# A change to a kernel

A Trainium2 kernel in Tile. Each change is traced through the code before it is run; then its result is given, and at the end why.

## The inputs

From the reference program:

~~~python
D_MODEL = 1024
BATCH = 1
SEQ = 2048
DEPTH = 1
DEC_BATCH = 8
DEC_SEQ = 4
PAST_LEN = 8192
PAGE_SIZE = 128
HEAD_DIM = 64
N_ATT_HEADS = 8
ATT_WIDTH = N_ATT_HEADS * HEAD_DIM
ATT_SCALE = HEAD_DIM ** -0.5
DILATED_GROUPS = ((128, 1), (512, 4), (2048, 16))
WINDOW_MAX = 2048
BAND_BLOCK = 128
ROPE_THETA = 10000.0
N_RET_HEADS = 4
RET_QK_DIM = 64
RET_V_DIM = 128
RET_QK_WIDTH = N_RET_HEADS * RET_QK_DIM
RET_V_WIDTH = N_RET_HEADS * RET_V_DIM
RET_CHUNK = 128
MIX_WIDTH = RET_V_WIDTH + ATT_WIDTH
IN_WIDTHS = (RET_QK_WIDTH, RET_QK_WIDTH, RET_V_WIDTH, RET_V_WIDTH, ATT_WIDTH, ATT_WIDTH, ATT_WIDTH)
IN_WIDTH = 2 * RET_QK_WIDTH + 2 * RET_V_WIDTH + 3 * ATT_WIDTH
D_FF = -(-8 * D_MODEL // (3 * 256)) * 256
N_MOD = 6
EPS = 1e-6
kernel_name = 'hymba_retention_dilated_attn_step'
_drawn_inputs = setup_inputs
def setup_inputs(seed: int = 0) -> dict:
    key = jax.random.key(seed)
    ks = jax.random.split(key, 18)
    buf = min(WINDOW_MAX, PAST_LEN)
    def nrm(k, shape, scale):
        return jax.random.normal(k, shape, jnp.float32) * scale
    return {
        'x_prompt': nrm(ks[0], (BATCH, SEQ, D_MODEL), 1.0),
        'x_sample': nrm(ks[1], (DEC_BATCH, DEC_SEQ, D_MODEL), 1.0),
        'cache_attn_k': nrm(ks[2], (DEPTH, DEC_BATCH, buf, N_ATT_HEADS, HEAD_DIM), 1.0),
        'cache_attn_v': nrm(ks[3], (DEPTH, DEC_BATCH, buf, N_ATT_HEADS, HEAD_DIM), 1.0),
        'state_ret': nrm(ks[4], (DEPTH, DEC_BATCH, N_RET_HEADS, RET_QK_DIM, RET_V_DIM), 1.0),
        'c_prompt': nrm(ks[5], (BATCH, D_MODEL), 1.0),
        'c_sample': nrm(ks[6], (DEC_BATCH, D_MODEL), 1.0),
        'w_ada': nrm(ks[7], (DEPTH, D_MODEL, N_MOD * D_MODEL), 0.5 * D_MODEL ** -0.5),
        'b_ada': nrm(ks[8], (DEPTH, N_MOD * D_MODEL), 0.02),
        'norm1_g': 1.0 + nrm(ks[9], (DEPTH, D_MODEL), 0.02),
        'w_in': nrm(ks[10], (DEPTH, D_MODEL, IN_WIDTH), D_MODEL ** -0.5),
        'w_out': nrm(ks[11], (DEPTH, MIX_WIDTH, D_MODEL), MIX_WIDTH ** -0.5),
        'norm2_g': 1.0 + nrm(ks[12], (DEPTH, D_MODEL), 0.02),
        'w_gate': nrm(ks[13], (DEPTH, D_MODEL, D_FF), D_MODEL ** -0.5),
        'w_up': nrm(ks[14], (DEPTH, D_MODEL, D_FF), D_MODEL ** -0.5),
        'w_down': nrm(ks[15], (DEPTH, D_FF, D_MODEL), D_FF ** -0.5),
        'final_g': 1.0 + nrm(ks[16], (D_MODEL,), 0.02),
    }
def setup_inputs(seed=0):
    import zlib
    import numpy as np
    out = dict(_drawn_inputs(seed))
    spreads = {}
    factors = {'cache_attn_k': 2.982, 'norm2_g': 8.0, 'final_g': 2.853}
    for name, (base, spread) in spreads.items():
        noise = np.random.default_rng([zlib.crc32(name.encode()), seed]).standard_normal(out[name].shape)
        drawn = base * np.exp(spread * noise) if base else spread * noise
        out[name] = jnp.asarray(drawn.astype(out[name].dtype))
    for name, factor in factors.items():
        out[name] = (out[name] * factor).astype(out[name].dtype)
    return out
~~~

## The kernel

This version passes the check below. Parts that the changes do not touch are left out, as marked.

~~~python
from contextlib import ExitStack
import concourse.bass as bass
import concourse.tile as tile
from concourse import mybir
from concourse._compat import with_exitstack
F32 = mybir.dt.float32
F32R = mybir.dt.float32r
AF = mybir.ActivationFunctionType
ALU = mybir.AluOpType
PSUM = bass.MemoryType.PSUM
DRAM = bass.MemoryType.DRAM
T, DM, NS, NB, NT4 = 2048, 1024, 32, 8, 4
HD, NAH, NRH, RV = 64, 8, 4, 128
DFF, NFF = 2816, 22
EPS = 1e-6
NEG = -1.0e30
HT = 1024
# ... lines 18 to 81 left out
def hybrid_step(ctx: ExitStack, tc: tile.TileContext, i: dict, o: dict):
    nc = tc.nc
    pe, act, dve, pool, sp = nc.tensor, nc.scalar, nc.vector, nc.gpsimd, nc.sync
    def f32(ap):
        return ap.bitcast(F32)
# ... lines 87 to 101 left out
    def phase():
        s = ExitStack()
        def pools(name, bufs, space=None):
            uid[0] += 1
            kw = {"reuse_waits": "tile"} if space is None else {"space": space, "reuse_waits": "tile"}
# ... lines 107 to 162 left out
    def phase_in():
        st, P = phase()
        with st:
# ... lines 166 to 204 left out
            pieces = [(j, p) for j in range(len(jobs)) for p in range(8)]
# ... lines 206 to 212 left out
                    t = wraw.tile([128, 512], F32, tag="raw", name="raw")
                    dma(t, i["w_in"][0, p * 128:(p + 1) * 128, n * 512:(n + 1) * 512])
                    raws[j, p] = t
            def split_next(eng=None):
                if nsplit[0] < len(pieces):
# ... lines 218 to 221 left out
                    hi, lo = whls[j]
# ... lines 223 to 243 left out
            def norm1a(t):
                x = xts.pop(t)
                xn = xnp.tile([128, DM], F32, tag="xn", name="xn")
                s3 = sm.tile([128, 3], F32, tag="s3", name="s3")
                act.activation(xn, x, AF.Square, accum_out=s3[:, 0:1])
                rstd_of(s3[:, 2:3], s3[:, 0:1], DM, s3[:, 1:2])
                dve.tensor_scalar(xn, x, s3[:, 2:3], None, ALU.mult)
                xns[t] = xn
            def norm1b(t):
                xn = xns.pop(t)
                h = tp.tile([128, 8, 128], F32, tag="h", name="h")
                for g in range(2):
# ... lines 256 to 258 left out
                    for k in range(4):
                        kk = 4 * g + k
                        dve.tensor_scalar(h[:, kk], pt[:, k * 128:(k + 1) * 128], modA[0][:, kk, 0:1], modB[0][:, kk, 0:1],
                                          ALU.mult, ALU.add)
# ... lines 263 to 265 left out
                pool.tensor_tensor(hl, h, f32(hh), ALU.subtract)
                hTs[t] = (hh, hl)
            def norm_sample(x, hilo_hi, hilo_lo, which, ppool):
                s3 = sm.tile([128, 3], F32, tag="s3", name="s3")
                xsn = xnp.tile([128, DM], F32, tag="xn", name="xsn")[0:NS]
                act.activation(xsn, x, AF.Square, accum_out=s3[0:NS, 0:1])
                rstd_of(s3[0:NS, 2:3], s3[0:NS, 0:1], DM, s3[0:NS, 1:2])
                dve.tensor_scalar(xsn, x, s3[0:NS, 2:3], None, ALU.mult)
                pt = ppool.tile([128, 512], F32, tag="T", name="xsT")
                v = pt[:, 0:256].rearrange("p (k b t) -> p k b t", k=8, t=4)
                for k in range(8):
                    pe.transpose(pt[:, k * 32:(k + 1) * 32], xsn[:, k * 128:(k + 1) * 128], ident[0:NS, 0:NS])
                t = tp.tile([128, 8, 128], F32, tag="h", name="hs")
                tv = t[:, 0:2, :].rearrange("p a (b t) -> p (a b) t", t=4).rearrange("p (k b) t -> p k b t", k=8)
                for b in range(NB):
                    a_ = modA[which][:, :, 1 + b:2 + b].to_broadcast([128, 8, 4])
                    b_ = modB[which][:, :, 1 + b:2 + b].to_broadcast([128, 8, 4])
                    dve.tensor_tensor(tv[:, :, b], v[:, :, b], a_, ALU.mult)
                    dve.tensor_tensor(tv[:, :, b], tv[:, :, b], b_, ALU.add)
                tf = t[:, 0:2, :].rearrange("p a n -> p (a n)").rearrange("p (k n) -> p k n", k=8)
                act.copy(hilo_hi, tf)
                dve.tensor_tensor(hilo_lo, tf, f32(hilo_hi), ALU.subtract)
            def qk_out(t, which, z):
                hi = zhp.tile([128, 512], F32R, tag="zhi", name="zhi")
                lo = zhp.tile([128, 512], F32R, tag="zlo", name="zlo")
                act.copy(hi, z)
                pool.tensor_tensor(lo, z, f32(hi), ALU.subtract)
                return t, which, hi, lo
            def qk_T(t, which, hi, lo):
                for a, s in enumerate((hi, lo)):
# ... lines 296 to 301 left out
            def gemm(t, c, j):
                hi, lo = whls[j]
                hh, hl = hTs[t]
                ps = psz.tile([128, 512], F32, tag="z", name="z")
                for k in range(8):
                    pe.matmul(ps, hh[:, k, :], hi[:, k, :], start=(k == 0), stop=False)
                    pe.matmul(ps, hh[:, k, :], lo[:, k, :], start=False, stop=False)
                for k in range(8):
                    pe.matmul(ps, hl[:, k, :], hi[:, k, :], start=False, stop=(k == 7))
                return ps
            def evac(t, c, ps):
                r0 = t * 128
                if c in (0, 3, 4):
                    tab = tabs.pop((t, c))
# ... lines 316 to 319 left out
                elif c == 1:
# ... lines 321 to 323 left out
                elif c == 2:
# ... lines 325 to 327 left out
                elif c in (3, 4):
# ... lines 329 to 333 left out
                else:
# ... lines 335 to 340 left out
                    pool.tensor_tensor(v[:, :, 0:64], zv, f32(v[:, :, 64:128]), ALU.subtract)
# ... lines 342 to 348 left out
            def sample_chunk(c, j):
                hi, lo = whls[j]
                ps = psz.tile([128, 512], F32, tag="z", name="zsps")
                for w_i, w in enumerate((hi, lo)):
# ... lines 353 to 355 left out
                s = zp.tile([128, 512], F32, tag="z", name="zs")[0:NS]
                act.copy(s, ps[32:64, :])
                dve.tensor_tensor(s, ps[0:32, :], s, ALU.add)
                if c in (0, 3, 4):
                    rotate(s, s, rots[:, 1 if c else 0].rearrange("p (o a) v d -> p o a v d", o=1), max(0, c - 2), rp, NS, "s")
                elif c == 2:
# ... lines 362 to 372 left out
            for a in range(2):
                vst.append(one.tile([128, NAH, 128], F32R, name=f"vst{a}"))
# ... lines 375 to 395 left out
            for j, (hf, c) in enumerate(jobs):
                for s in range(8):
                    t = hf * 8 + s
                    load_next()
                    tn, cn = (t + 1, c) if s < 7 else (hf * 8, c + 1) if c < 5 else (8, 0)
                    if cn in (0, 3, 4) and not (hf == 1 and c == 5 and s == 7):
                        load_tab(tn, cn)
                    if hf == 0 and c == 0:
# ... lines 404 to 411 left out
                    if len(pend) > 1 or pend and c == 5:
                        qk_T(*pend.pop(0))
                    e = evac(t, c, ps)
                    if e:
                        pend.append(e)
                    if hf == 0 and (c == 4 and s >= 5 or c == 5 and s < 5):
                        load_x(s + 3 if c == 4 else 11 + s)
                    if hf == 0 and c == 4 and s == 7:
                        norm1a(8)
                    if hf == 0 and c == 5:
# ... lines 422 to 425 left out
                if hf == 0:
                    if c == 0:
                        xs = xp.tile([128, DM], F32, tag="x", name="xs")[0:NS]
# ... lines 429 to 431 left out
                whls.pop(j)
            while pend:
                qk_T(*pend.pop(0))
            settle()
    def attention():
        st, P = phase()
        with st:
# ... lines 439 to 459 left out
            def load_qk(h):
# ... lines 461 to 465 left out
                r = slice(h * 64, h * 64 + 64)
# ... lines 467 to 485 left out
            for b in range(4):
                for j in range(2):
                    groups.append([unit(4, b, 2 * j + e) for e in range(2)])
                for j in range(2):
                    groups.append([unit(1, 4 * b + 2 * j + e) for e in range(2)])
            NG = len(groups)
            def row_max(h, gi):
# ... lines 493 to 496 left out
                for step, t0, prev, _, _, mc in groups[gi]:
# ... lines 498 to 501 left out
                    kc = slice(k0, k0 + (n - 1) * step + 1, step)
                    qc = slice(t0, t0 + 127 * step + 1, step)
                    pe.matmul(s, d["qh"][:, qc], d["ks"][:, kc], start=True, stop=False)
                    pe.matmul(s, d["ql"][0:64, qc], d["k2"][0:64, kc], start=False, stop=True)
                    todo.append((s, n, mc, off))
                junk = jk.tile([128, 512], F32, tag="j", name="junk")
                for s, n, mc, off in todo:
                    dve.tensor_tensor_reduce(out=junk[:, off - n:off], in0=s, in1=mask[:, 256 - n:256], scale=1.0, scalar=-3.0e38,
                                             op0=ALU.add, op1=ALU.max, accum_out=d["m"][:, mc:mc + 1])
# ... lines 511 to 525 left out
            def stats2(h):
# ... lines 527 to 531 left out
                dve.tensor_scalar(n[:, 0], r[:, 0], -1.0, None, ALU.mult)
                dve.scalar_tensor_tensor(n[:, 1], r[:, 0], -1.0, f32(n[:, 0]), ALU.mult, ALU.subtract)
# ... lines 534 to 538 left out
            def weights(h, gi):
# ... lines 540 to 542 left out
                ns = [256 if u[3] else 128 for u in groups[gi]]
                mk = maskr[:, 1 if groups[gi][0][0] == 1 else 0]
                if len(set(ns)) == 1:
                    m_ = mk[:, 0:ns[0]].rearrange("p (o n) -> p o n", o=1).to_broadcast([128, len(ns), ns[0]])
                    pe.matmul(ps[:, 0:sum(ns)].rearrange("p (o n) -> p o n", o=len(ns)), identr, m_, start=True, stop=False)
                else:
                    pe.matmul(ps[:, 0:384], identr, mk, start=True, stop=False)
                for x, (step, t0, _, nxt, kt, _) in enumerate(groups[gi]):
                    n = ns[x]
                    s = ps[:, off:off + n]
                    off += n
                    kc = slice(t0, t0 + 127 * step + 1, step)
# ... lines 555 to 561 left out
                    pe.matmul(s, d["k2"][0:66, kc], q2, start=False, stop=(x == len(ns) - 1))
                p = pp.tile([128, 512], F32, tag="p", name="p")
                hi = ptp.tile([128, 512], F32R, tag="ph", name="ph")
                lo = ptp.tile([128, 512], F32R, tag="pl", name="pl")
                act.activation(p[:, 0:off], ps[:, 0:off], AF.Exp)
                act.copy(hi[:, 0:off], p[:, 0:off])
                (dve if gi in DV else pool).tensor_tensor(lo[:, 0:off], p[:, 0:off], f32(hi[:, 0:off]), ALU.subtract)
                return h, gi, hi, lo
            ACC = {}
            def values(h, gi, hi, lo):
# ... lines 572 to 579 left out
                for j, (step, t0, _, nxt, kt, _) in enumerate(groups[gi]):
                    n = 256 if nxt else 128
                    for e in range(n // 128):
                        q0 = t0 + 128 * step * e
                        cs = slice(off + 128 * e, off + 128 * e + 128)
                        if step == 16:
                            todo.append(("d", slice(128 * j, 128 * j + 128), step, kt, cs))
                        else:
                            todo.append((q0 // 512, q0 % 512 // (128 if step == 1 else 1), step, kt, cs))
                    off += n
                for x, (b, oc, step, kt, cs) in enumerate(todo):
# ... lines 591 to 600 left out
                    elif step == 4:
# ... lines 602 to 604 left out
                    ph, pl = hi[:, cs], lo[:, cs]
# ... lines 606 to 610 left out
                if gi < 4:
                    ov = d["y"].rearrange("p (u r) -> p r u", r=16)[:, 4 * gi:4 * gi + 4]
                    act.copy(ov, ACC.pop("d")[0:66].rearrange("p (r u) -> p r u", r=4))
                elif (gi - 4) % 4 == 3:
                    s = slice(512 * bank, 512 * bank + 512)
                    y = d["y"][:, s].rearrange("p (i r) -> p r i", r=4)
                    dve.tensor_tensor(y, ACC.pop(bank)[0:66].rearrange("p (r i) -> p r i", r=4), y, ALU.add)
# ... lines 618 to 635 left out
            def finish1(h, bank):
                s = slice(512 * bank, 512 * bank + 512)
# ... lines 638 to 640 left out
                dve.tensor_tensor(rb, H[h]["y"][0:64, s], rb, ALU.mult)
            def finish2(h, bank):
                s = slice(512 * bank, 512 * bank + 512)
                rb = H[h].pop(("rb", bank))
                hi = fin.tile([64, 512], F32R, tag="yh", name="yh")
                lo = fin.tile([64, 512], F32R, tag="yl", name="yl")
                act.copy(hi, rb)
                dve.tensor_tensor(lo, rb, f32(hi), ALU.subtract)
                r0 = 512 + h * 64
                for a, t in enumerate((hi, lo)):
                    later(d_mix[a][r0:r0 + 64, s], t)
                if bank == 3:
                    H.pop(h)
# ... lines 654 to 662 left out
            for a in range(3):
                dve.tensor_scalar(k2s[a][64:66], zero[64:66, 0:1].to_broadcast([2, T]), 1.0, None, ALU.add)
            for t in [v16] + v1s + v4s:
                pool.tensor_scalar(t[:, :, 128:130], zero[:, 0:32].rearrange("p (b d) -> p b d", d=2), 1.0, None, ALU.add)
# ... lines 667 to 675 left out
            for n in range(A0, NAH * NG + LAG + 18):
                tick()
                h, s = divmod(n, NG)
                if 0 <= h < NAH:
                    q.append(weights(h, s))
# ... lines 681 to 690 left out
                for f in due.pop(n, []):
                    f()
                if q and (len(q) > LAG or h == NAH):
                    a = q.pop(0)
                    f = values(*a)
                    if f and f[1] == 3:
                        for x, g in ((1, den1), (3, den1r), (5, den2), (6, den2w), (8, den2r)):
                            due.setdefault(n + x, []).append(lambda h=a[0], g=g: g(h))
                        for b in range(4):
                            due.setdefault(n + 10 + b, []).append(lambda h=a[0], b=b: finish1(h, b))
                            due.setdefault(n + 11 + b, []).append(lambda h=a[0], b=b: finish2(h, b))
# ... lines 702 to 708 left out
    def mixing():
        st, P = phase()
        with st:
# ... lines 712 to 739 left out
            def rk(c):
                d = S[c]
                kz = d["kz"] = wk.tile([128, 256], F32, tag="kz", name="kz")
                pool.tensor_tensor(kz.rearrange("p (h d) -> p h d", d=64), d["z"][:, 256:512].rearrange("p (h d) -> p h d", d=64),
                                   xz.rearrange("p (h o) -> p h o", o=1).to_broadcast([128, 4, 64]), ALU.mult)
            def r1(c):
# ... lines 746 to 752 left out
                for e in range(2):
                    es = slice(64 * e, 64 * e + 64)
                    act.copy(qpad[c % 2][es, e::2], v[es])
                    if c:
                        dve.tensor_tensor(qxpad[c % 2][es, e::2], v[es], xit[es, e::2], ALU.mult)
                act.copy(kT, pt[:, 256:512].rearrange("p (k n) -> p k n", k=2))
            def r2(c):
# ... lines 760 to 764 left out
                dve.tensor_tensor(ss, sc, intra, ALU.mult)
            def r3(c):
# ... lines 767 to 779 left out
                for h in range(4):
                    act.activation(y[:, h], op[:, h], AF.Square, accum_out=st4[:, 0, h:h + 1])
                pool.tensor_scalar(st4[:, 1], st4[:, 0], 1.0 / RV, EPS, ALU.mult, ALU.add)
                pool.tensor_tensor(st4[:, 2], st4[:, 1], nhalf, ALU.pow)
                for h in range(4):
# ... lines 785 to 787 left out
                    if c:
                        dve.scalar_tensor_tensor(r, r, _gpow(h, 128), u, ALU.mult, ALU.add)
                    else:
                        dve.tensor_copy(r, u)
                for h in range(4):
                    dve.scalar_tensor_tensor(y[:, h], op[:, h], st4[:, 2, h:h + 1], z[:, 1024 + h * 128:1152 + h * 128],
                                             ALU.mult, ALU.mult)
            def r4(c):
                d = S.pop(c)
# ... lines 797 to 800 left out
                hi = wk.tile([128, 4, 128], F32R, tag="yh", name="yh")
                lo = wk.tile([128, 4, 128], F32R, tag="yl", name="yl")
                act.copy(hi, v)
                dve.tensor_tensor(lo, v, f32(hi), ALU.subtract)
                for a, s in enumerate((hi, lo)):
# ... lines 806 to 809 left out
            def ada_load():
                if apieces:
                    n, q = apieces.pop(0)
                    t = arp.tile([128, 2, 512], F32, tag="r", name="ar")
                    dma(t, i["w_ada"][0, q * 256:(q + 1) * 256, n * 512:(n + 1) * 512].rearrange("(k p) n -> p k n", p=128))
                    if q == 0:
                        b = A[n] = amod.tile([9, 512], F32, tag="b", name="ab")
                        dma(b, i["b_ada"][:, n * 512:(n + 1) * 512].to_broadcast([9, 512]))
                    araw.append((n, q, t))
            def ada_split():
                if araw:
                    n, q, t = araw.pop(0)
# ... lines 822 to 828 stand in the diff
                    return
                n, q, hi, lo = A["q"].pop(0)
                if q == 0:
                    A["ps"] = pD.tile([128, 512], F32, tag="d", name="adaps")
                ps = A["ps"]
                for k in range(2):
                    pe.matmul(ps[0:42, :], cs2[:, 2 * q + k, :], hi[:, k], start=(q == 0 and k == 0), stop=False)
                    pe.matmul(ps[0:42, :], cs2[:, 2 * q + k, :], lo[:, k], start=False, stop=(q == 3 and k == 1))
                if q == 3:
                    m = amod.tile([9, 512], F32, tag="m", name="am")
                    act.copy(m, ps[32:41, :])
                    dve.tensor_tensor(m, ps[0:9, :], m, ALU.add)
                    dve.tensor_tensor(m, m, A.pop(n), ALU.add)
# ... lines 842 to 845 left out
            def ada_T():
                if "T" not in A:
                    return
                n, m = A.pop("T")
# ... lines 850 to 869 left out
            zs = one.tile([NS, 2560], F32, name="zs")
            def sa1():
# ... lines 872 to 877 left out
                dve.tensor_tensor(kn[1], kv_, f32(kn[0]), ALU.subtract)
                for k in range(4):
                    for e in range(2):
                        ps = slice(64 * e, 64 * e + 64)
                        src = pt[ps, k * 32:k * 32 + 32].rearrange("p (b t) -> p b t", t=4)
                        act.copy(qb[0][ps, k, :, 2 * k + e, :], src)
                        dve.tensor_tensor(qb[1][ps, k, :, 2 * k + e, :], src, f32(qb[0][ps, k, :, 2 * k + e, :]), ALU.subtract)
            def sr1():
                pool.tensor_tensor(qx.rearrange("p (h d) -> p h d", d=64), zs[:, 0:256].rearrange("p (h d) -> p h d", d=64),
                                   sx[:, 0].rearrange("p (h o) -> p h o", o=1).to_broadcast([32, 4, 64]), ALU.mult)
            def sr2():
# ... lines 889 to 894 left out
                for a in range(2):
                    for e in range(2):
                        es = slice(64 * e, 64 * e + 64)
                        act.copy(qz[es, a, e::2], pt[es, 128 * a:128 * a + 64].rearrange("p (k n) -> p k n", k=2))
            def sr3():
# ... lines 900 to 902 left out
                dve.tensor_tensor(scs, ps[0:32, 0:128].rearrange("p (h n) -> p h n", h=4), sintra, ALU.mult)
# ... lines 904 to 912 left out
            def sr5():
# ... lines 914 to 916 left out
                for h in range(4):
                    act.activation(ys[:, h * 128:(h + 1) * 128], pt[0:32, h * 128:(h + 1) * 128], AF.Square,
                                   accum_out=st4s[:, 0, h:h + 1])
                pool.tensor_scalar(st4s[:, 1], st4s[:, 0], 1.0 / RV, EPS, ALU.mult, ALU.add)
                pool.tensor_tensor(st4s[:, 2], st4s[:, 1], nhalf[0:32], ALU.pow)
                for h in range(4):
                    s = slice(h * 128, (h + 1) * 128)
                    dve.scalar_tensor_tensor(ys[:, s], pt[0:32, s], st4s[:, 2, h:h + 1], zs[:, 1024 + h * 128:1152 + h * 128],
                                             ALU.mult, ALU.mult)
            def sr6():
# ... lines 927 to 931 left out
                dve.tensor_tensor(mixs[:, 0:4, 32:64], v, f32(mixs[:, 0:4, 0:32]), ALU.subtract)
            KZ = {}
            def sk(b):
                k = KZ[b] = swk.tile([32, 4, 64], F32, tag="kzb", name="kzb")
                pool.tensor_tensor(k, zs[:, 256:512].rearrange("p (h d) -> p h d", d=64),
                                   sx[:, 1 + b].rearrange("p (h o) -> p h o", o=1).to_broadcast([32, 4, 64]), ALU.mult)
            def su(b):
                k = KZ.pop(b)
# ... lines 940 to 943 left out
                for h in range(4):
                    pr, off = h // 2, 64 * (h % 2)
                    r = st0[off:off + 64, b, pr, :]
                    dve.scalar_tensor_tensor(r, r, _gpow(h, 4), pu[off:off + 64, pr * 256 + 2 * off:pr * 256 + 2 * off + 128], ALU.mult,
                                             ALU.add)
# ... lines 949 to 951 left out
            raw, KT, VH, B = {}, {}, {}, {}
            def load_kv(which, x):
# ... lines 954 to 956 left out
                t = raw[which, x] = kvp.tile([128, 512], F32, tag=which, name=f"s{which}")
# ... lines 958 to 962 left out
                if which == "v" and n == 0:
                    vn = raw["n", b] = vnp.tile([4, 512], F32, tag="vn", name="vn")
                    dma(vn, d_zs[4 * b:4 * b + 4, 2560:3072])
            def k_T(x):
                k = raw.pop(("k", x))
# ... lines 968 to 974 left out
                dve.tensor_tensor(kl, v, f32(kh), ALU.subtract)
                KT[x] = (kh, kl)
            def scores(x):
                b, n = divmod(x, 7)
                kh, kl = KT.pop(x)
# ... lines 980 to 982 left out
                    B[b]["ps"] = pS.tile([128, 512], F32, tag="s", name="sps")
                d = B[b]
                ps = d["ps"]
                parts = [(kh, kl, slice(0, 128), slice(128 * (n % 4), 128 * (n % 4) + 128))]
                if n == 6:
                    parts.append((kn[0], kn[1], slice(4 * b, 4 * b + 4), slice(384, 388)))
# ... lines 989 to 994 left out
                if n in (3, 6):
                    hf = n // 4
                    w = 388 if hf else 512
                    dve.tensor_tensor_reduce(out=d["S"][:, 512 * hf:512 * hf + w], in0=ps[0:32, 0:w],
                                             in1=smask[:, 512 * hf:512 * hf + w], scale=1.0, scalar=-3.0e38, op0=ALU.add,
                                             op1=ALU.max, accum_out=d["m"][:, hf:hf + 1])
                if n == 6:
                    m, S_ = d["m"], d["S"]
                    dve.tensor_tensor(m[:, 0:1], m[:, 0:1], m[:, 1:2], ALU.max)
                    dve.tensor_scalar(m[:, 0:1], m[:, 0:1], -1.0, None, ALU.mult)
                    act.activation(S_, S_, AF.Exp, bias=m[:, 0:1], accum_out=m[:, 2:3])
                    dve.reciprocal(m[:, 3:4], m[:, 2:3])
            def weights_T(b):
# ... lines 1008 to 1016 left out
                dve.tensor_tensor(PT[:, 0:7, 32:64], pv, f32(PT[:, 0:7, 0:32]), ALU.subtract)
                dve.tensor_tensor(PT[0:4, 7, 32:64], pt[0:4, 224:256], f32(PT[0:4, 7, 0:32]), ALU.subtract)
            def v_split(x):
                b, n = divmod(x, 7)
                v = raw.pop(("v", x))
# ... lines 1022 to 1024 left out
                pool.tensor_tensor(vl, v, f32(vh), ALU.subtract)
                VH[x] = (vh, vl)
                if n == 0:
                    vn = raw.pop(("n", b))
# ... lines 1029 to 1031 left out
                    pool.tensor_tensor(vnl, vn, f32(vnh), ALU.subtract)
                    VH["n", b] = (vnh, vnl)
            def values(x):
# ... lines 1035 to 1039 left out
                for a, v in enumerate(VH.pop(x)):
                    pe.matmul(po[0:64], d["PT"][:, n, :], v, start=(n == 0 and a == 0), stop=False)
                if n == 6:
                    for a, v in enumerate(VH.pop(("n", b))):
# ... lines 1044 to 1046 left out
                    dve.tensor_tensor(t, po[0:32], t, ALU.add)
                    dve.scalar_tensor_tensor(t, t, d["m"][:, 3:4], sblk, ALU.mult, ALU.mult)
            def gather(b):
                t = B.pop(b)["t"]
# ... lines 1051 to 1055 left out
                dve.tensor_tensor(mixs[:, 4:8, 32 + 4 * b:36 + 4 * b], v, f32(mixs[:, 4:8, 4 * b:4 * b + 4]), ALU.subtract)
# ... lines 1057 to 1081 left out
            dve.tensor_tensor(cs2[:, :, 32:41], csT, f32(cs2[:, :, 0:9]), ALU.subtract)
# ... lines 1083 to 1087 left out
            nada = 0
            for s in range(NP + VL + 3):
                tick()
                load_kv("k", s + 3)
                load_kv("v", s - VL + 3)
                if s % 3 == 0 and s // 3 + 1 < 16:
                    r0_(s // 3 + 1)
                if s == 0:
                    sa1()
                    rk(0)
                if s < NP:
                    k_T(s)
# ... lines 1100 to 1110 stand in the diff
                    if c < 16:
                        r1(c)
                    if 0 <= c - 1 < 16:
                        r3(c - 1)
                elif p == 1 and c < 16:
                    r2(c)
                    if c + 1 < 16:
                        rk(c + 1)
                elif p == 2 and 0 <= c - 1 < 16:
                    r4(c - 1)
# ... lines 1121 to 1126 stand in the diff
                if 0 <= s - VL - 1 < NP:
                    values(s - VL - 1)
                b, n = divmod(s - VL - 9, 7)
                if n == 0 and 0 <= b < 8:
                    gather(b)
                if s >= 2 and side:
                    f = side.pop(0)
                    if f:
                        f()
            while araw or A.get("q") or "T" in A:
                ada_T()
                ada_split()
# ... lines 1139 to 1142 left out
    def phase_out(h2):
        st, P = phase()
        with st:
# ... lines 1146 to 1151 left out
            hp = P("ohl", 1)
# ... lines 1153 to 1155 left out
            w = [one.tile([128, 8, DM], F32R, name=f"wo{a}") for a in range(2)]
            g1 = one.tile([128, DM], F32, name="g1b")
# ... lines 1158 to 1163 left out
            def load_x(t):
                x = Xs[t] = xp.tile([128, DM], F32, tag="x", name="ox")
                dma(x, i["x_prompt"][0, t * 128:(t + 1) * 128, :])
            load(0)
            for k in range(8):
                t = (xp, x1p, xnp)[k % 3].tile([128, DM], F32, tag=("x", "x1", "xn")[k % 3], name="wor")
                dma(t, i["w_out"][0, k * 128:(k + 1) * 128, :])
                act.copy(w[0][:, k], t)
                dve.tensor_tensor(w[1][:, k], t, f32(w[0][:, k]), ALU.subtract)
            dma(g1, d_g[0:1, 0, :].to_broadcast([128, DM]))
            def stage1(t):
                m = L.pop(t)
                pss = [psz.tile([128, 512], F32, tag="z", name="oz") for c in range(2)]
                if t == 0:
                    for k in range(8):
                        for c, ps in enumerate(pss):
                            cs = slice(c * 512, c * 512 + 512)
                            pe.matmul(ps, m[0][:, k], w[0][:, k, cs], start=(k == 0), stop=False)
                            pe.matmul(ps, m[0][:, k], w[1][:, k, cs], start=False, stop=False)
                            pe.matmul(ps, m[1][:, k], w[0][:, k, cs], start=False, stop=(k == 7))
                else:
                    for c, ps in enumerate(pss):
                        cs = slice(c * 512, c * 512 + 512)
                        for k in range(8):
                            pe.matmul(ps, m[0][:, k], w[0][:, k, cs], start=(k == 0), stop=False)
                            pe.matmul(ps, m[0][:, k], w[1][:, k, cs], start=False, stop=False)
                        for k in range(8):
                            pe.matmul(ps, m[1][:, k], w[0][:, k, cs], start=False, stop=(k == 7))
                return pss
            def stage1e(t, pss):
                x = Xs.pop(t)
                x1 = x1p.tile([128, DM], F32, tag="x1", name="x1")
                s3 = smo.tile([128, 4], F32, tag="s3", name="os3")
                xn = Xn[t] = xnp.tile([128, DM], F32, tag="xn", name="oxn")
                for c, ps in enumerate(pss):
                    cs = slice(c * 512, c * 512 + 512)
                    dve.tensor_tensor(x1[:, cs], ps, g1[:, cs], ALU.mult)
                    dve.tensor_tensor(x1[:, cs], x1[:, cs], x[:, cs], ALU.add)
                    act.activation(xn[:, cs], x1[:, cs], AF.Square, accum_out=s3[:, c:c + 1])
                later(d_x1[t * 128:(t + 1) * 128, :], x1)
                pool.tensor_tensor(s3[:, 0:1], s3[:, 0:1], s3[:, 1:2], ALU.add)
                pool.tensor_scalar(s3[:, 2:3], s3[:, 0:1], 1.0 / DM, EPS, ALU.mult, ALU.add)
                pool.tensor_tensor(s3[:, 3:4], s3[:, 2:3], nhalf[:, 0:1], ALU.pow)
                dve.tensor_scalar(xn, x1, s3[:, 3:4], None, ALU.mult)
            def stage2(t):
                xn = Xn.pop(t)
                h = h_p.tile([128, 8, 128], F32, tag="h", name="oh")
                for g in range(2):
# ... lines 1212 to 1214 left out
                    for k in range(4):
# ... lines 1216 to 1219 left out
                        else:
                            dve.tensor_scalar(h[:, kk], v, modA[1][:, kk, 0:1], modB[1][:, kk, 0:1], ALU.mult, ALU.add)
# ... lines 1222 to 1224 left out
                else:
                    hh = hp.tile([128, 8, 128], F32R, tag="hh", name="ohh")
                    hl = hp.tile([128, 8, 128], F32R, tag="hl", name="ohl")
                act.copy(hh, h)
                pool.tensor_tensor(hl, h, f32(hh), ALU.subtract)
# ... lines 1230 to 1233 left out
            def sample1():
                x1s = SM["x1"] = one.tile([NS, DM], F32, name="x1s")
                g1s = xp.tile([128, DM], F32, tag="x", name="g1s")[0:NS]
                for b in range(NB):
                    dma(g1s[4 * b:4 * b + 4, :], d_g[1 + b:2 + b, 0, :].to_broadcast([4, DM]))
                xs = xp.tile([128, DM], F32, tag="x", name="oxs")[0:NS]
                dma(xs, i["x_sample"].rearrange("b t d -> (b t) d"))
                for c in range(2):
                    cs = slice(c * 512, c * 512 + 512)
                    ps = psz.tile([128, 512], F32, tag="z", name="ozs")
                    for a in range(2):
                        for k in range(8):
                            pe.matmul(ps[0:64], mixs[:, k, :], w[a][:, k, cs], start=(a == 0 and k == 0), stop=(a == 1 and k == 7))
                    act.copy(x1s[:, cs], ps[32:64])
                    dve.tensor_tensor(x1s[:, cs], ps[0:32], x1s[:, cs], ALU.add)
                dve.tensor_tensor(x1s, x1s, g1s, ALU.mult)
                dve.tensor_tensor(x1s, x1s, xs, ALU.add)
                later(d_x1s, x1s)
                xn = SM["xn"] = one.tile([NS, DM], F32, name="oxns")
                s3 = smo.tile([128, 4], F32, tag="s3", name="os3")
                act.activation(xn, x1s, AF.Square, accum_out=s3[0:NS, 0:1])
                rstd_of(s3[0:NS, 2:3], s3[0:NS, 0:1], DM, s3[0:NS, 1:2])
                dve.tensor_scalar(xn, x1s, s3[0:NS, 2:3], None, ALU.mult)
            def sample2():
# ... lines 1258 to 1260 left out
                for k in range(8):
                    pe.transpose(pt[:, k * 32:(k + 1) * 32], xn[:, k * 128:(k + 1) * 128], ident[0:NS, 0:NS])
                t = one.tile([128, 8, 32], F32, name="ohs")
                tv = t.rearrange("p k (b t) -> p k b t", t=4)
                for b in range(NB):
                    dve.tensor_tensor(tv[:, :, b], v[:, :, b], modA[1][:, :, 1 + b:2 + b].to_broadcast([128, 8, 4]), ALU.mult)
                    dve.tensor_tensor(tv[:, :, b], tv[:, :, b], modB[1][:, :, 1 + b:2 + b].to_broadcast([128, 8, 4]), ALU.add)
# ... lines 1268 to 1270 left out
                dve.tensor_tensor(hl, t, f32(hh), ALU.subtract)
                for a, s in enumerate((hh, hl)):
                    later(d_h2[a][:, T:T + NS].rearrange("(k p) n -> p k n", p=128), s)
# ... lines 1274 to 1285 left out
                    sample1()
                if 1 <= n < 17:
                    stage2(n - 1)
                if n == 6:
                    sample2()
                if n + 1 < 16:
                    load_x(n + 1)
                if pss:
                    stage1e(n, pss)
            settle()
    def phase_ff(h2):
        st, P = phase()
# ... lines 1298 to 1304 stand in the diff
            tp = P("ft", 2)
            accp = P("facc", 1)
            smf = P("fsm", 4)
            xo = P("fx", 3)
            psg = P("fpg", 4, PSUM)
            psd = P("fpd", 4, PSUM)
            seqf = [(hf, f) for hf in range(2) for f in range(NFF)]
            NF = len(seqf)
            pieces = [(0, "g", 0), (0, "g", 1), (0, "u", 0), (0, "u", 1)]
            for n in range(NF):
                pieces += [(n + 1, "g", 0), (n + 1, "g", 1), (n + 1, "u", 0), (n, "d", 0), (n, "d", 1), (n + 1, "u", 1)]
            pieces = [p for p in pieces if p[0] < NF]
            raw, W = {}, {}
            nl, ns_ = [0], [0]
            def load_next():
                if nl[0] < len(pieces):
                    n, w, p = pieces[nl[0]]
                    nl[0] += 1
                    f = seqf[n][1]
                    if w == "d":
                        t = wdr.tile([128, 512], F32, tag="d", name="dr")
                        dma(t, i["w_down"][0, f * 128:(f + 1) * 128, p * 512:(p + 1) * 512])
                    else:
                        t = wr.tile([128, 4, 128], F32, tag="g", name="gr")
                        src = i["w_gate"] if w == "g" else i["w_up"]
                        dma(t, src[0, p * 512:(p + 1) * 512, f * 128:(f + 1) * 128].rearrange("(k p) n -> p k n", p=128))
                    raw[n, w, p] = t
            def split_next(eng=None):
                if ns_[0] < len(pieces):
                    n, w, p = pieces[ns_[0]]
                    ns_[0] += 1
                    t = raw.pop((n, w, p))
                    if w == "d":
                        if p == 0:
                            W[n, w] = [wd.tile([128, DM], F32R, tag=f"d{a}", name=f"d{a}") for a in range(2)]
                        hi, lo = (a[:, p * 512:p * 512 + 512] for a in W[n, w])
                    else:
                        hi, lo = W[n, w, p] = [gu.tile([128, 4, 128], F32R, tag=f"g{a}", name=f"g{a}") for a in range(2)]
                    act.copy(hi, t)
                    (eng or pool).tensor_tensor(lo, t, f32(hi), ALU.subtract)
# ... lines 1345 to 1349 left out
            g2 = one.tile([128, DM], F32, name="g2b")
            fg = one.tile([128, DM], F32, name="fgb")
            dma(g2, d_g[0:1, 1, :].to_broadcast([128, DM]))
            dma(fg, i["final_g"].rearrange("(o d) -> o d", o=1).to_broadcast([128, DM]))
            def load_h2(hf, c):
                c0, n = CH[hf][c]
                for a in range(2):
                    dma(h2[c][a][:, :, 0:n], d_h2[a][:, hf * HT + c0:hf * HT + c0 + n].rearrange("(k p) n -> p k n", p=128))
            FF, FS = {}, {}
            GU = {}
            def gate_up(n, c):
                hf, f = seqf[n]
                if c == 0:
                    GU[0] = [[W.pop((n, w, p)) for p in range(2)] for w in "gu"]
                    FF[n] = [ffp.tile([128, HT], F32R, tag=f"f{a}", name=f"f{a}") for a in range(2)]
                ff = FF[n]
                c0, w = CH[hf][c]
                xh, xl = (t[:, :, 0:w] for t in h2[c])
                pss = []
                for ww in GU[0]:
                    ps = psg.tile([128, 512], F32, tag="g", name="fg")
# ... lines 1371 to 1376 left out
                    pss.append(ps)
                sg = tp.tile([128, 384], F32, tag="sg", name="sg")
                act.activation(sg[:, 0:w], pss[0][:, 0:w], AF.Silu)
                dve.tensor_tensor(sg[:, 0:w], pss[1][:, 0:w], sg[:, 0:w], ALU.mult)
                np_ = min(c0 + w, HT) - c0
                act.copy(ff[0][:, c0:c0 + np_], sg[:, 0:np_])
                pool.tensor_tensor(ff[1][:, c0:c0 + np_], sg[:, 0:np_], f32(ff[0][:, c0:c0 + np_]), ALU.subtract)
                if np_ < w:
                    fs = FS[n] = ffp.tile([128, 64], F32R, tag="fs", name="fs")
                    act.copy(fs[:, 0:32], sg[:, np_:w])
                    pool.tensor_tensor(fs[:, 32:64], sg[:, np_:w], f32(fs[:, 0:32]), ALU.subtract)
                for _ in range(2):
                    load_next()
# ... lines 1390 to 1396 stand in the diff
                if t == 8:
                    for q, n in enumerate(ns):
                        for a in range(2):
                            pe.matmul(ps[0:64], FS[n], W[n, "d"][a][:, cs], start=(q == 0 and a == 0),
                                      stop=(q == len(ns) - 1 and a == 1))
                    acc, ps = acs[:, cs], ps[0:64]
                else:
                    tt = slice(t * 128, t * 128 + 128)
                    for q, n in enumerate(ns):
                        d, f = W[n, "d"], FF[n]
                        pe.matmul(ps, f[0][:, tt], d[0][:, cs], start=(q == 0), stop=False)
# ... lines 1408 to 1501 stand in the diff
            h2p = P("h2", 1)
            h2 = [[h2p.tile([128, 8, n], F32R, name=f"h2{c}{a}") for a in range(2)] for c, (_, n) in enumerate(CH[1])]
            phase_out(h2)
            phase_ff(h2)
    with tc.manual_schedule():
        phase_in()
        attention()
        mixing()
        phase_tail()
_INS = ["x_prompt", "x_sample", "cache_attn_k", "cache_attn_v", "state_ret", "c_prompt", "c_sample", "w_ada", "b_ada",
        "norm1_g", "w_in", "w_out", "norm2_g", "w_gate", "w_up", "w_down", "final_g"]
# ... lines 1513 to 1535 left out
~~~

## The check

Each version is built for the chip and then run in the instruction-level simulator with its race detector on. The run must end, and the outputs must be finite and agree with the reference within bounds. A version can fail by a data race, a semaphore race, a deadlock, NaN or inf, wrong values, a read of memory that it has not written, or a refusal by the build. The simulator fills memory that was never written with NaN and refuses most reads of bytes that still belong to an earlier tile. Tile gives a tile its slot at its first write; tiles of one tag take their slots in the order in which the code first writes them, while other ready work may be reordered; a deadlock over slots is found when the kernel is built. The race detector takes semaphore waits and drains, with what follows from them, as order. Queue order serves between TensorE's matmuls and transposes, except in the row-tile case below; on another engine it does not order a compute instruction's write after an earlier compute instruction's read, whatever the distance. It also counts as data races, when nothing orders them, two engines on one PSUM bank and 32-partition quadrant, reads included; two matmuls from different row tiles of one tiling mode into one bank and quadrant; and two Pool instructions in which different Q7 cores both read or both write the same 16 partitions, the cores being counted from each operand's start partition. A wait on an engine's compute instruction covers its earlier compute instructions. Most reads of SBUF or PSUM bytes last written under another tensor's name are refused, padding included.

## Change 1, to the kernel above

~~~diff
--- before.py
+++ after.py
@@ -822,7 +822,8 @@
                     hi = ahl.tile([128, 2, 512], F32R, tag="h", name="ah")
                     lo = ahl.tile([128, 2, 512], F32R, tag="l", name="al")
                     act.copy(hi, t)
-                    pool.tensor_tensor(lo, t, f32(hi), ALU.subtract)
+                    pool.tensor_tensor(lo[:, 0], t[:, 0], f32(hi[:, 0]), ALU.subtract)
+                    dve.tensor_tensor(lo[:, 1], t[:, 1], f32(hi[:, 1]), ALU.subtract)
                     A.setdefault("q", []).append((n, q, hi, lo))
             def ada_mm():
                 if not A.get("q"):
@@ -1100,11 +1101,10 @@
                 if 0 <= s - VL < NP:
                     v_split(s - VL)
                 c, p = divmod(s - 1, 3)
-                ada = nada < 34 and nada * 52 <= s * 34
+                ada = nada < 35 and nada * 52 <= s * 35
                 if ada:
                     ada_load()
                     ada_T()
-                    ada_split()
                 if 1 <= s <= NP:
                     scores(s - 1)
                 if p == 0:
@@ -1121,6 +1121,7 @@
                 if ada:
                     nada += 1
                     ada_mm()
+                    ada_split()
                 b, n = divmod(s - 8, 7)
                 if n == 1 and 0 <= b < 8:
                     weights_T(b)
@@ -1298,7 +1299,7 @@
         with st:
             one = P("fo", 1)
             wr = P("fwr", 3)
-            gu = P("fgu", 7)
+            gu = P("fgu", 6)
             wd = P("fwd", 2)
             wdr = P("fwdr", 2)
             ffp = P("fff", 2)
@@ -1390,7 +1391,7 @@
                     split_next()
             accs = [accp.tile([128, DM], F32, name=f"acc{t}") for t in range(8)]
             acs = one.tile([64, DM], F32, name="accs")
-            def down(ns, t, c):
+            def down(ns, t, c, raw=False):
                 f0 = seqf[ns[0]][1]
                 cs = slice(c * 512, c * 512 + 512)
                 ps = psd.tile([128, 512], F32, tag="d", name="fd")
@@ -1408,94 +1409,124 @@
                         pe.matmul(ps, f[0][:, tt], d[1][:, cs], start=False, stop=False)
                         pe.matmul(ps, f[1][:, tt], d[0][:, cs], start=False, stop=(q == len(ns) - 1))
                     acc = accs[t][:, cs]
+                if raw:
+                    return ps
                 if f0 == 0:
                     act.copy(acc, ps)
                 else:
                     dve.tensor_tensor(acc, ps, acc, ALU.add)
-            X = {}
+            X = {"as": one.tile([NS, DM], F32, name="fas")}
+            TM = {}
             def rows(hf, t):
                 return slice(hf * HT + t * 128, hf * HT + t * 128 + 128)
-            def fin_load(hf, t):
+            def pre_load(hf, t):
                 x = X[hf, t] = xo.tile([128, DM], F32, tag="x", name="fx")
                 if t < 8:
                     dma(x, d_x1[rows(hf, t), :])
                 else:
                     dma(x[0:NS], d_x1s)
-                    g = X["g2s"] = xo.tile([128, DM], F32, tag="x", name="g2s")
+                    g = X["g2s"] = one.tile([NS, DM], F32, name="g2s")
                     for b in range(NB):
                         dma(g[4 * b:4 * b + 4, :], d_g[1 + b:2 + b, 1, :].to_broadcast([4, DM]))
-            def fin1(hf, t):
-                x = X[hf, t]
+            def pre(hf, t):
+                x = X.pop((hf, t))
                 if t < 8:
                     a, g, np_ = accs[t], g2, 128
                 else:
                     a, g, np_ = X["as"], X["g2s"], NS
-                    act.copy(a[0:NS], acs[32:64])
-                    dve.tensor_tensor(a[0:NS], acs[0:32], a[0:NS], ALU.add)
-                dve.tensor_tensor(a[0:np_], a[0:np_], g[0:np_], ALU.mult)
-                pool.tensor_tensor(a[0:np_], a[0:np_], x[0:np_], ALU.add)
-            def fin2(hf, t):
-                x = X.pop((hf, t))
+                    act.copy(a, acs[32:64])
+                    dve.tensor_tensor(a, acs[0:32], a, ALU.add)
+                dve.tensor_tensor(a, a, g, ALU.mult)
+                pool.tensor_tensor(a, a, x[0:np_], ALU.add)
+            def last_sum(ns, hf, t):
+                x = TM[hf, t] = xo.tile([128, DM], F32, tag="x", name="ft")
+                if t < 8:
+                    for c in range(2):
+                        cs = slice(c * 512, c * 512 + 512)
+                        dve.tensor_tensor(x[:, cs], down(ns, t, c, True), g2[:, cs], ALU.mult)
+                    pool.tensor_tensor(accs[t], accs[t], x, ALU.add)
+                else:
+                    x = x[0:NS]
+                    for c in range(2):
+                        cs = slice(c * 512, c * 512 + 512)
+                        ps = down(ns, t, c, True)
+                        act.copy(x[:, cs], ps[32:64])
+                        dve.tensor_tensor(x[:, cs], ps[0:32], x[:, cs], ALU.add)
+                    dve.tensor_tensor(x, x, X["g2s"], ALU.mult)
+                    pool.tensor_tensor(X["as"], X["as"], x, ALU.add)
+            def fin_rms(hf, t):
+                x = TM[hf, t]
                 np_ = 128 if t < 8 else NS
                 a = accs[t] if t < 8 else X["as"]
                 s3 = smf.tile([128, 3], F32, tag="s3", name="fs3")[0:np_]
-                x, a = x[0:np_], a[0:np_]
-                act.activation(x, a, AF.Square, accum_out=s3[:, 0:1])
+                act.activation(x[0:np_], a, AF.Square, accum_out=s3[:, 0:1])
                 pool.tensor_scalar(s3[:, 1:2], s3[:, 0:1], 1.0 / DM, EPS, ALU.mult, ALU.add)
                 pool.tensor_tensor(s3[:, 2:3], s3[:, 1:2], nhalf[0:np_, 0:1], ALU.pow)
-                dve.scalar_tensor_tensor(x, a, s3[:, 2:3], fg[0:np_], ALU.mult, ALU.mult)
+                X["s", hf, t] = s3
+            def fin_out(hf, t):
+                x = TM.pop((hf, t))
+                np_ = 128 if t < 8 else NS
+                a = accs[t] if t < 8 else X["as"]
+                x = x[0:np_]
+                dve.scalar_tensor_tensor(x, a, X.pop(("s", hf, t))[:, 2:3], fg[0:np_], ALU.mult, ALU.mult)
                 if t < 8:
                     dma(o["y_prompt"][0, rows(hf, t), :], x)
                 else:
                     dma(o["y_sample"].rearrange("b t d -> (b t) d"), x)
+            fq = []
+            def fin_step(ns, hf, t):
+                if len(fq) > 1:
+                    fin_out(*fq[-2])
+                if fq:
+                    fin_rms(*fq[-1])
+                if t is not None:
+                    last_sum(ns, hf, t)
+                    fq.append((hf, t))
+                elif fq:
+                    fq.append(None)
+            def fin_end():
+                fin_out(*fq[-2])
+                fin_rms(*fq[-1])
+                fin_out(*fq[-1])
+                fq.clear()
             SLOT = [range(0, 3), range(3, 6), range(6, 9)]
-            fq = []
-            def fin_step(hf, t):
-                fq.append((hf, t))
-                fin1(hf, t)
-                if len(fq) > 1:
-                    fin2(*fq.pop(0))
             for n in range(NF):
                 hf, f = seqf[n]
                 for c in range(3):
+                    if n == NF - 1 and c == 2:
+                        for t in range(5):
+                            fin_step([n - 1, n], 1, t)
                     gate_up(n, c)
-                    if n == NF - 1 and c == 0:
+                    if n == 0 or n == NF - 1:
                         continue
-                    if n == NF - 1:
-                        for t in SLOT[c - 1]:
-                            fin_load(1, t)
-                            for q in range(2):
-                                down([n - 1, n], t, q)
-                            fin_step(1, t)
-                        continue
-                    if n and seqf[n - 1][1] == NFF - 1 and c == 0:
-                        fin_load(0, 0)
+                    hp, fp = seqf[n - 1]
                     for t in SLOT[c]:
-                        if n == 0 or t == 8 and seqf[n - 1][0] == 0:
+                        if t == 8 and hp == 0:
                             continue
-                        last0 = seqf[n - 1] == (0, NFF - 1)
-                        if last0 and t + 1 < 8:
-                            fin_load(0, t + 1)
+                        ahead = fp == NFF - 2 and hp == 0 or fp == NFF - 3 and hp == 1
+                        if (hp, fp) == (0, NFF - 1):
+                            fin_step([n - 1], 0, t)
+                            continue
+                        if ahead:
+                            if t == 0:
+                                pre_load(hp, 0)
+                            if t + 1 < (9 if hp else 8):
+                                pre_load(hp, t + 1)
                         for q in range(2):
                             down([n - 1], t, q)
-                        if last0:
-                            fin_step(0, t)
+                        if ahead:
+                            pre(hp, t)
                     if n == NFF - 1:
                         load_h2(1, c)
-                if n and seqf[n - 1] == (0, NFF - 1):
-                    fin2(*fq.pop(0))
+                if (n and seqf[n - 1] == (0, NFF - 1)):
+                    fin_end()
                 if n and n < NF - 1:
                     W.pop((n - 1, "d"))
                     FF.pop(n - 1)
             n = NF - 1
-            X["as"] = one.tile([128, DM], F32, name="fas")
-            for t in (8, 6, 7):
-                fin_load(1, t)
-                for q in range(2):
-                    down([n - 1, n], t, q)
-                fin_step(1, t)
-            while fq:
-                fin2(*fq.pop(0))
+            for t in (5, 8, 6, 7):
+                fin_step([n - 1, n], 1, t)
+            fin_end()
     def phase_tail():
         st, P = phase()
         with st:
~~~

### Trace

1. Hunks in order.
 - ada_split: the low-half subtract is cut in two, index 0 on Pool and index 1 on Vector. It touches `ahl` tags "h"/"l" and the raw tile.
 - Mixing loop: the ada count goes from 34 to 35, and `ada_split()` moves from before the matmuls to after `ada_mm()`.
 - `gu` pool: 7 to 6 buffers (tags g0, g1).
 - `down` gains `raw`, which returns the PSUM tile (`psd`, 4 buffers) unevacuated.
 - The finish is rewritten: `X["as"]` and `X["g2s"]` are in pool `one`; `pre_load`, `pre`, `last_sum`, `fin_rms`, `fin_out`, `fin_step` and `fin_end` use `xo` (3 buffers) and `smf` (4).
 - Main loop: `ahead` selects where x is folded in early; the last n runs t=0..4 before `gate_up(n, 2)`, then 5, 8, 6, 7.

2. ada_split operands: `lo[:, 1], t[:, 1], f32(hi[:, 1])` are [128,512] SBUF slices starting at partition 0, legal on Vector. Both halves of `lo` are written before `ada_mm` reads `lo[:, k]` for k=0,1. Closed.

3. Does moving the split lose a piece? In an ada step, load appends to `araw`, `ada_mm` pops an entry queued by the previous ada step (or returns on an empty queue), and split appends one. One more step is needed, and 35 replaces 34. The end loop `while araw or A.get("q") or "T" in A` drains remainders. At most one hi/lo pair is waiting when the next split is written after the matmuls, so the need for `ahl` slots does not grow. `ada_T` still precedes `ada_mm`. Closed.

4. Arithmetic of the finish, first half. At n=21, hp=0 and fp=20=NFF-2, so `ahead` is true: after `down([20], t, q)`, `pre` makes accs[t] = accs[t]*g2 + x1. At n=22, (hp, fp)=(0, 21): `last_sum([21])` adds ps*g2. The sum equals the old (acc+ps)*g2+x1 up to rounding. t=8 is skipped for hp=0.

5. Second half: NF=44. `ahead` needs fp=19, so n-1=41 and n=42. Remaining are 42 and 43, exactly `[n - 1, n]` at n=43. For t=8, `pre` folds `acs[32:64]` and `acs[0:32]` into `X["as"]` once; `last_sum` then adds the last two products times g2s. `pre_load(1, 8)` writes g2s at t=7, before `pre(1, 8)`. Closed.

6. `fin_step` by hand: t=0: sum(0). t=1: rms(0), sum(1). t=2: out(0), rms(1), sum(2). `fin_end` outputs the last two. At most two `TM` tiles are live before a third request, after `fin_out` has read the older one; three slots serve. `x[0:NS]` is rebound only locally, and `fin_rms` writes `x[0:np_]` before `fin_out`. Closed.

7. Do t=0..4 read unwritten parts of FF[43]? They read columns 0..639, after gate_up c=0 and c=1. CH is left out; the three parts cover 1056 columns and `sg` caps a part at 384, so c=2 starts no earlier than 1056-384=672. 640 is below that. W[43,"d"] comes from the pieces (43,d,0) and (43,d,1), the only ones left after the filter, and they have been split before c=2. Closed.

8. Space: `gu` loses 2 tags x 4*128*4 = 4096 bytes per partition; g2s in `one` adds 4096; "as" already reserved 4096. Neutral.

9. Is `gu` with 6 slots per tag enough? Pieces for step n come as (n+1,g,0),(n+1,g,1) | (n+1,u,0),(n,d,0) | (n,d,1),(n+1,u,1), two splits at the end of each `gate_up`. The opening splits are left out, but `gate_up(0, 0)` pops four pieces of n=0, so at least four come first; more would only make the need earlier. During gate_up(n, ·), `GU[0]` holds four pieces of n until the matmuls of c=2. After c=0 two of n+1 join: 6. In c=1, (n+1,u,0) is the seventh. With 7 it fits, and the eighth, (n+1,u,1), comes after the matmuls of c=2. With 6 the seventh must wait for (n,g,0), still to be read by `gate_up(n, 2)`.

10. Does that wait close a cycle? The order is written under `tc.manual_schedule()`. At n=1, c=1, the split's `act.copy(hi, t)` for (2,u,0) waits on the c=2 matmuls. Next come `down([0], t, q)` for t=3,4,5: six `psd` tiles on four slots. Here f0 = 0, so the evacuation is `act.copy(acc, ps)`, behind the stopped copy on the Scalar queue, which the Trainium skill's PSUM page calls strict FIFO. The fifth `down` needs a slot that only that evacuation frees. The Tensor queue stands at the fifth `down`, before the matmuls of `gate_up(1, 2)`, which alone release (1,g,0). In the written order c=2 cannot pass the fifth `down`.

11. Does every n lock? At n=0 no downs stand between c=1 and c=2, so a per-engine order passes. At n=2 the evacuation is `dve.tensor_tensor(acc, ps, acc, ALU.add)`, not on Scalar, and c=2 is reached. At n=22 `fin_rms` of t=2 sits behind the stopped Scalar copy, and `fin_out` stops Vector at t=4; but t=4 and t=5 fill just four `psd` slots after t=3 was evacuated, so c=2 is reached. n=23 has f0=0 again and repeats n=1. So n=1 is the first closed cycle, provided the written order of each engine holds.

12. Could it be escaped? If the evacuating `act.copy` were moved ahead of the waiting one, or the matmuls of c=2 ahead of the fifth `down`. Each pair is independent in data, so a reordering scheduler could do so; how far the manual schedule allows it is not in the printed lines. The passing code's 7 is exactly what the written order needs.

13. Weighing: the new finish holds in values, indices and lifetimes. The one fault is the seventh `gu` tile, requested in c=1 while six are held to c=2, with Scalar needed to drain `psd` in between. The forecast is a deadlock over slots, most likely found when the kernel is built, with the remaining doubt on reordering under the manual schedule.

Verdict before the run: it deadlocks (chance of passing: 30 in 100).

### Result

The version deadlocked.

~~~text
DeadlockException: Deadlock detected!
Tile gr_17269 (needed by I-17270, InstDMACopy from kernel.py::90) is waiting for a slot of tag 'g' of pool 'fwr57' (bufs=3); all of that tag's slots are held by gr_17071, gr_17174, gr_17265.
Tile g0_17170 (needed by I-17172, InstTensorCopy from kernel.py::1344) is waiting for a slot of tag 'g0' (without tag= or offset=, a tile's tag is its name) of pool 'fgu58' (bufs=6); all of that tag's slots are held by g0_16872, g0_16878, g0_16939, g0_17010, g0_17073, g0_17079.
Tile fd_17200 (needed by I-17201, InstMatmult from kernel.py::1408) is waiting for a slot of tag 'd' of pool 'fpd67' (bufs=4); all of that tag's slots are held by fd_17180, fd_17185, fd_17190, fd_17195.
If the tiles on a line above must be live at the same time, raise bufs= for their tag or give some of them another tag.
  line 1563, in kernel: with tile.TileContext(nc) as tc:
~~~

## Trying a fix

Steps 9 and 10 found this: `g0_17170`, the seventh tile against six slots of `fgu58`, stops `act.copy(hi, t)`, and `fd_17200` is the fifth `down` tile on four. The repair restores seven, paying its 4096 bytes by keeping "as" in `acs[0:NS]`.

~~~diff
--- before.py
+++ after.py
@@ -1300,5 +1300,5 @@
             one = P("fo", 1)
             wr = P("fwr", 3)
-            gu = P("fgu", 6)
+            gu = P("fgu", 7)
             wd = P("fwd", 2)
             wdr = P("fwdr", 2)
@@ -1416,5 +1416,5 @@
                 else:
                     dve.tensor_tensor(acc, ps, acc, ALU.add)
-            X = {"as": one.tile([NS, DM], F32, name="fas")}
+            X = {}
             TM = {}
             def rows(hf, t):
@@ -1434,7 +1434,9 @@
                     a, g, np_ = accs[t], g2, 128
                 else:
-                    a, g, np_ = X["as"], X["g2s"], NS
-                    act.copy(a, acs[32:64])
-                    dve.tensor_tensor(a, acs[0:32], a, ALU.add)
+                    a, g, np_ = acs[0:NS], X["g2s"], NS
+                    X["as"] = a
+                    low = xo.tile([128, DM], F32, tag="x", name="fas")[0:NS]
+                    act.copy(low, acs[32:64])
+                    dve.tensor_tensor(a, a, low, ALU.add)
                 dve.tensor_tensor(a, a, g, ALU.mult)
                 pool.tensor_tensor(a, a, x[0:np_], ALU.add)
~~~

Seven slots hold (2,u,0) until the matmuls of c=2, so Scalar can drain `psd` again. The extra 4096 bytes are those of the removed "as" tile, so the total stays neutral. After n=42 nothing sums into `acs`, and its temporary takes the `xo` slot that `pre(1, 6)` has freed. The remaining risk is a fault in the new finish or in the moved `ada_split` that the deadlock hid; the counts argue against it. Chance of passing: 84 in 100.

The patched version passed the check.

The run confirms that seven `gu` slots and the smaller `one` fit and finish with right values; the patched version was not run on a chip. The patch cures the fault, undoing only the cut to 6. "After n=42 nothing sums into `acs`" is false: `last_sum` adds to `X["as"]`, now `acs[0:NS]`. What stops is `down`'s own adding. Given up is the separate "as" tile; its fold now needs an `xo` slot.

## Why change 1 failed

The rule is in the message: when all slots of a tag are held, its next tile waits. That wait becomes a deadlock where the release itself needs work that stands behind the wait; here the engine stopped by it must also empty the PSUM tiles that stand before the releasing matmuls. Seven slots protected these lines in the passing kernel: the seventh g tile of c=1 fitted, and the eighth came only after the c=2 matmuls.

On a chip. The build stops while the instructions are being ordered, so no program exists and nothing reaches a chip.

The trace in hindsight. Steps 9 and 10 decided it, and they hold. The result settles the doubt of step 12: no reordering brought the evacuating copy forward. Step 9's start rested on left-out opening splits; the held tiles fit its minimum of four. Step 7 also leans on those splits, for `W[43, "d"]`. Step 8's count let the patched version pay for the seventh slot by giving up the "as" tile. Step 11's account of n=2, 22 and 23 with six slots was not reached by any run.

To carry over. When a pool that is filled ahead of its readers loses a buffer, count the live tiles at each prefetch point in written order. If one must wait, check whether the instructions that release its slot need anything that the stopped engine has still to do, such as emptying a PSUM tag that stands before the releasing matmuls.
